# A change to a kernel

A Trainium2 kernel in raw Bass. Each change is traced through the code before it is run; then its result is given, and at the end why.

## The inputs

From the reference program:

~~~python
D_MODEL = 1024
BATCH = 1
SEQ = 1024
DEPTH = 1
HG_HEADS = 8
HG_KEY = 128
HG_VAL = D_MODEL // HG_HEADS
HG_FDIM = HG_HEADS * HG_KEY
HG_VDIM = HG_HEADS * HG_VAL
HG_CHUNK = 64
ATT_GROUPS = ((128, 1), (512, 4), (2048, 16))
N_GROUPS = 3
ATT_HEADS = 8
ATT_HEAD_DIM = 64
ATT_DIM = ATT_HEADS * ATT_HEAD_DIM
ROPE_THETA = 10000.0
N_BRANCH = 2
NORM_EPS = 1e-6
IN_SIZES = (HG_FDIM, HG_FDIM, HG_VDIM, HG_VDIM, 3 * N_GROUPS * ATT_DIM, ATT_DIM, N_BRANCH * D_MODEL)
IN_COLS = HG_FDIM * 2 + HG_VDIM * 2 + 3 * N_GROUPS * ATT_DIM + ATT_DIM + N_BRANCH * D_MODEL
IN_SPLITS = (HG_FDIM, 2 * HG_FDIM, 2 * HG_FDIM + HG_VDIM, 2 * HG_FDIM + 2 * HG_VDIM,
             2 * HG_FDIM + 2 * HG_VDIM + 3 * N_GROUPS * ATT_DIM,
             2 * HG_FDIM + 2 * HG_VDIM + 3 * N_GROUPS * ATT_DIM + ATT_DIM)
kernel_name = "hybrid_hgrn2_dilated_attn_gated_merge"
_drawn_inputs = setup_inputs
def setup_inputs(seed: int = 0) -> dict:
    key = jax.random.key(seed)
    ks = jax.random.split(key, 12)
    x = jax.random.normal(ks[0], (BATCH, SEQ, D_MODEL), jnp.float32)
    offsets = jax.random.randint(ks[1], (BATCH, 1), 0, 4096, dtype=jnp.int32)
    positions = offsets + jnp.arange(SEQ, dtype=jnp.int32)[None, :]
    norm_w = 1.0 + 0.02 * jax.random.normal(ks[2], (DEPTH, D_MODEL), jnp.float32)
    w_in = jax.random.normal(ks[3], (DEPTH, D_MODEL, IN_COLS), jnp.float32) * D_MODEL ** -0.5
    lb_logits = 0.5 * jax.random.normal(ks[4], (DEPTH + 1, HG_FDIM), jnp.float32)
    hgrn_norm_w = 1.0 + 0.02 * jax.random.normal(ks[5], (DEPTH, HG_VAL), jnp.float32)
    w_branch_a = jax.random.normal(ks[6], (DEPTH, HG_VDIM, D_MODEL), jnp.float32) * HG_VDIM ** -0.5
    w_branch_b = jax.random.normal(ks[7], (DEPTH, ATT_DIM, D_MODEL), jnp.float32) * ATT_DIM ** -0.5
    w_out = jax.random.normal(ks[8], (DEPTH, D_MODEL, D_MODEL), jnp.float32) * D_MODEL ** -0.5
    final_norm_w = 1.0 + 0.02 * jax.random.normal(ks[9], (D_MODEL,), jnp.float32)
    return {"x": x, "positions": positions, "norm_w": norm_w, "w_in": w_in, "lb_logits": lb_logits,
            "hgrn_norm_w": hgrn_norm_w, "w_branch_a": w_branch_a, "w_branch_b": w_branch_b,
            "w_out": w_out, "final_norm_w": final_norm_w}
def setup_inputs(seed=0):
    import zlib
    import numpy as np
    out = dict(_drawn_inputs(seed))
    spreads = {}
    factors = {'norm_w': 5.93, 'lb_logits': 3.166, 'hgrn_norm_w': 23.616, 'final_norm_w': 8.113}
    for name, (base, spread) in spreads.items():
        noise = np.random.default_rng([zlib.crc32(name.encode()), seed]).standard_normal(out[name].shape)
        drawn = base * np.exp(spread * noise) if base else spread * noise
        out[name] = __import__('jax').numpy.asarray(drawn.astype(out[name].dtype))
    for name, factor in factors.items():
        out[name] = (out[name] * factor).astype(out[name].dtype)
    return out
~~~

## The kernel

This version passes the check below. Parts that the changes do not touch are left out, as marked.

~~~python
import numpy as np
from contextlib import ExitStack
import concourse.bass as bass
from concourse import mybir
P = 128
D_MODEL = 1024
SEQ = 1024
KT = D_MODEL // P
HEADS = 8
NB = SEQ // P
HALF = SEQ // 2
GROUPS = 3
DILATIONS = (1, 4, 16)
PAIRS = 4
EDIM = 64
HG_CHUNKS = 6
# ... lines 17 to 22 left out
NEG = -1e30
ROPE_THETA = 10000.0
TINY = 2.0 ** -64
def chunk_columns():
    hq, hf, hi, hg = (n * D_MODEL for n in range(4))
# ... lines 28 to 31 left out
    cols = []
# ... lines 33 to 40 left out
def shape_constants():
    s = np.arange(P)[:, None]
    level = np.zeros((2 + len(LEVELS[2:]), P, P), np.float32)
    c = np.arange(64)[None, :]
    level[0] = np.tile((s == 2 * c) | (s == 2 * c + 1), (1, 2))
    level[1] = np.tile(s == 2 * c, (1, 2))
    for j, span in enumerate(LEVELS[2:]):
        t = (c // span) * 2 * span + span + c % span
        level[j + 2] = np.tile((t // (2 * span) == s // (2 * span)) & (s % (2 * span) < span), (1, 2))
    i = np.arange(P)[None, :]
# ... lines 51 to 70 stand in the diff
    u8, i32 = mybir.dt.uint8, mybir.dt.int32
    ACT = mybir.ActivationFunctionType
    ALU = mybir.AluOpType
    ctx = ExitStack()
    with ctx:
        sem = lambda name: ctx.enter_context(nc.semaphore(name))
        top = [0]
        def place(name, shape, dt=f32):
            n = int(np.prod(shape[1:])) * {f32: 4, f32r: 4, i32: 4, bf16: 2, u8: 1}[dt]
            t = nc.alloc_sbuf_tensor_at(name, shape, dt, offset=top[0])
            top[0] += (n + 31) // 32 * 32
            assert top[0] <= nc.sbuf_usable_end // 32 * 32, (name, top[0])
            return t
        top[0] = (nc.sbuf_base + 31) // 32 * 32
        ident = place("ident", [P, P])
        col = place("col", [P, 4])
        norm_w = place("norm_w", [P, KT])
        w_stage = [place(f"w_stage{s}", [P, KT, P]) for s in range(2)]
        w_hi_at = top[0]
        w_hi = [place(f"w_hi{s}", [P, KT, P], f32r) for s in range(2)]
        w_lo = [place(f"w_lo{s}", [P, KT, P], f32r) for s in range(2)]
        top[0] = w_hi_at
# ... lines 93 to 110 stand in the diff
        level_mask = place("level_mask", [P, 6, HALF], u8)
        reset = place("reset", [P, SEQ])
# ... lines 113 to 118 left out
        lf = place("lf", [P, SEQ])
# ... lines 120 to 122 left out
        vv = place("vv", [P, NB, P])
        gg = place("gg", [P, SEQ])
# ... lines 125 to 138 left out
        sq_at = top[0]
        o_rs = place("o_rs", [P, SEQ])
        o_a = place("o_a", [P, SEQ])
        top[0] = sq_at
        sq_lo = place("sq_lo", [P, SEQ], f32r)
        sq_hi = place("sq_hi", [P, SEQ], f32r)
        gate = [place(f"gate{s}", [P, SEQ]) for s in range(2)]
# ... lines 146 to 179 stand in the diff
        ob_lo = place("ob_lo", [P, PAIRS, SEQ], f32r)
        mg_hi = place("mg_hi", [P, KT, SEQ], f32r)
# ... lines 182 to 189 stand in the diff
        br_in = [cos_t, sin_t, zz[0], zz[1]]
        top[0] = phase_base
        yy = place("yy", [P, NB, D_MODEL])
        fnw = part
        z_ps = [ctx.enter_context(nc.psum_tensor(f"z_ps{s}", [P, HALF], f32)) for s in range(2)]
        pa, pb, pc = (ctx.enter_context(nc.psum_tensor(n, [P, 2, HALF], f32)) for n in ("pa", "pb", "pc"))
# ... lines 196 to 201 stand in the diff
        x_loaded = [sem(f"x_loaded{t}") for t in range(NB)]
        ss_act, ss_dve, rms_done, rs_done, xn_done = (sem(n) for n in ("ss_act", "ss_dve", "rms_done", "rs_done", "xn_done"))
# ... lines 204 to 206 left out
        z_made = [sem(f"z_made{s}") for s in range(2)]
        z_taken = [sem(f"z_taken{s}") for s in range(2)]
        mask_done = sem("mask_done")
# ... lines 210 to 217 left out
        ors_done, on_done, oa_done = sem("ors_done"), sem("on_done"), sem("oa_done")
        sq_lo_done, oa_stored = sem("sq_lo_done"), sem("oa_stored")
# ... lines 220 to 227 stand in the diff
        st_made, pt_done, pu_made = sem("st_made"), sem("pt_done"), sem("pu_made")
        ob_taken = sem("ob_taken")
        den_ln, den_done, den_ag, ob_done, ob_stored = sem("den_ln"), sem("den_done"), sem("den_ag"), sem("ob_done"), sem("ob_stored")
# ... lines 231 to 242 left out
        first = lambda i: isinstance(i, int) and i == 0
        def value(eng, v):
            return v if isinstance(v, int) else eng.to_reg(v)
        UNITS = [(g, h, m) for g in range(GROUPS) for h in range(2) for m in range(4 if g < 2 else 2)]
        N_UNITS = len(UNITS)
        UNIT_SLOTS = {1: (0,), 2: (1, 2, 3), 3: (4, 5), 4: (6, 7), 5: (8, 9), 6: (10, 11), 7: (12, 13), 8: (14, 15),
                      9: (16, 17), 10: (18, 19)}
        SUM_AFTER = [1, 3, 5, 7, 9, 11, 13, 15, 16, 17, 18, 19]
# ... lines 251 to 258 stand in the diff
        N_MAX = 2 * GROUPS * NB
        max_count = lambda u: 2 * u if u <= 16 else 32 + 4 * (u - 16)
        def branch_tiles(n):
            return slice(0, HEADS) if n % 2 == 0 else slice(PAIRS * (n // 2 % 2), PAIRS * (n // 2 % 2 + 1))
        def out_stage(c):
            return out_stages[c if c < 6 else c - 6][:]
        max_bank = lambda g, m: pc if (g, m) == (2, 1) else pa
# ... lines 266 to 282 left out
        def _(sp):
# ... lines 284 to 290 left out
            for s, src in ((ident, "c_ident"), (norm_w, "norm_w")):
                sp.dma_start(s[:], d[src]).then_inc(const_in, 16)
# ... lines 293 to 298 left out
            sp.dma_start(pos_in[:].bitcast(i32), d["positions"].to_broadcast([P, SEQ])).then_inc(pos_loaded, 16)
# ... lines 300 to 308 stand in the diff
                        n = i * HG_CHUNKS + c
                        split = value(sp, n + 1)
                        sp.wait_ge(const_in, 32)
                        sp.wait_ge(w_lo_done, split)
                        sp.dma_start(w_stage[c % 2][:], d["w_in"][bass.ds(n + 2, 1)].rearrange("a p k c -> (a p) k c")).then_inc(w_loaded[c % 2], 16)
                    if prev and c == 1:
                        taken = value(sp, i * HG_CHUNKS)
# ... lines 316 to 323 left out
                    if cur and c == 5:
                        taken = value(sp, i * HG_CHUNKS + 5)
# ... lines 326 to 332 left out
            def load_stage(n, s):
                if isinstance(n, int) and n >= N_IN:
# ... lines 335 to 338 left out
                        src = d["w_out"][n - 16]
                    sp.dma_start(w_stage[s][:, 0:src.shape[1], :], src).then_inc(w_loaded[s], 16)
                else:
                    sp.dma_start(w_stage[s][:], d["w_in"][bass.ds(n, 1)].rearrange("a p k c -> (a p) k c")).then_inc(w_loaded[s], 16)
            def attention(i, prev, cur):
                for c in range(AT_CHUNKS):
                    n = N_HG + i * AT_CHUNKS + c
                    if cur:
                        split = value(sp, n + 1)
                        sp.wait_ge(const_in, 32)
                        sp.wait_ge(w_lo_done, split)
                        load_stage(n + 2, c % 2)
                    if first(i) and c == 1:
                        for s in range(2):
                            sp.wait_ge(z_taken[s], N_HG)
                        sp.dma_start(gate_d[1, HEADS - 1], gate[1][:]).then_inc(gate_stored[1], 16)
                        sp.wait_ge(lvl_made, N_UNIT_HG * HEADS)
# ... lines 356 to 361 stand in the diff
                            for s in range(2):
                                sp.wait_ge(gate_stored[s], 16 * HEADS)
# ... lines 364 to 386 stand in the diff
                        sp.wait_ge(ob_done, done)
                        sp.dma_start(o_b_d[bass.ds(i - 1, 1)].rearrange("a p t -> (a p) t"), o_b[:]).then_inc(ob_stored, 16)
            attention(0, False, True)
            with sp.Fori(1, PAIRS - 1) as i:
                attention(i, True, True)
            attention(PAIRS - 1, True, True)
            sp.wait_ge(rope_sum, 6 * PAIRS)
            for t in range(N_BR - 1):
                if t >= 4:
                    sp.wait_ge(br_lo_done, t - 3)
                src = o_a_d[t] if t < HEADS else o_b_d[t - HEADS]
                sp.dma_start(br_in[t % 4][:], src).then_inc(br_loaded[t % 4], 16)
            for j in range(KT):
                n = N_IN + 2 * j
# ... lines 401 to 430 left out
        @block.gpsimd
# ... lines 432 to 468 stand in the diff
                k, hf = u % KT, u // KT
# ... lines 470 to 508 left out
            def level_product(i, j):
# ... lines 510 to 518 left out
                if j == 0:
                    for c in range(NB):
                        q_side = qq[:, P * c:P * c + P].rearrange("p (n two) -> p n two", two=2)[:, :, 1]
# ... lines 522 to 586 left out
            def maxima(i, g, m, h):
                u = 2 * (g * 4 + m) + h
                if max_bank(g, m) is pc:
                    if not first(i):
                        pe.wait_ge(ob_taken, i * N_SUMS)
                elif u >= 2:
                    pe.wait_ge(mx_taken, i * N_MAX + max_count(u - 1))
# ... lines 594 to 608 stand in the diff
            def scores_t(i, u):
# ... lines 610 to 644 stand in the diff
                pe.wait_ge(pt_done, (i - 1) * N_UNITS + u + 1)
                made = (i - 1) * N_SUMS
                for blk, at, n in unit_keys(g, m):
                    for q in range(n):
                        bank = (blk + q) // 4
                        opens = (blk + q) % 4 == 0 and q == (1 if g == 0 and blk else 0)
                        closes = (blk + q) % 4 == 3 and q == 0
# ... lines 652 to 770 left out
        def _(act):
# ... lines 772 to 802 left out
            def take(n, hf, dst, func, **kw):
                act.wait_ge(z_made[hf], n + 1)
                nc.scalar.activation(dst[:, HALF * hf:HALF * (hf + 1)], z_ps[hf][:], func, **kw).then_inc(z_taken[hf], 1)
# ... lines 806 to 878 left out
            def attention(i, prev, cur):
                for slot in range(2 * AT_CHUNKS):
# ... lines 881 to 884 left out
                    if first(i):
# ... lines 886 to 888 left out
                        if slot == 5:
# ... lines 890 to 900 stand in the diff
                        if prev:
# ... lines 902 to 908 stand in the diff
                        act.wait_ge(avt_made, i * 3 + g + 1)
                        for b in range(2):
                            dst = vb[:, g, 4 * b:4 * b + 4, :].rearrange("p c (x e) -> p c x e", e=EDIM)[:, :, 0:3:2, :]
                            nc.scalar.activation(dst, pb[:, b, :].rearrange("p (c x e) -> p c x e", c=4, x=2), ACT.Copy).then_inc(av_taken, 1)
                    if cur:
# ... lines 914 to 934 stand in the diff
                        nc.scalar.activation(cos_t[:], cos_t[:], ACT.Sin).then_inc(sin_done, 1)
                        nc.scalar.activation(sin_t[:], sin_t[:], ACT.Sin).then_inc(sin_done, 1)
                    if prev and slot == (14 if cur else 13):
                        act.wait_ge(ob_taken, i * N_SUMS)
                        nc.scalar.activation(r_den[0:EDIM, :], acc[0][EDIM:P, :], ACT.Ln).then_inc(den_ln, 1)
                        nc.scalar.activation(r_den[EDIM:P, :], acc[1][0:EDIM, :], ACT.Ln).then_inc(den_ln, 1)
                        act.wait_ge(den_ln, 2 * i)
                        nc.scalar.activation(r_den[:], r_den[:], ACT.Exp, scale=-1.0).then_inc(den_done, 1)
                    if prev:
                        for u in UNIT_SLOTS.get(slot, ()):
                            act.wait_ge(st_made, (i - 1) * N_UNITS + u + 1)
                            cols = sum(P * k for _, _, k in unit_keys(UNITS[u][0], UNITS[u][2]))
                            if u >= 2:
                                act.wait_ge(pu_made, (i - 1) * N_UNITS + u - 1)
                            nc.scalar.activation(pt[u % 2][:, 0:cols], pb[:, u % 2, 0:cols], ACT.Exp).then_inc(pt_done, 1)
                    if not cur:
# ... lines 951 to 954 left out
                    if cur and slot == 17:
# ... lines 956 to 962 stand in the diff
                if t == HEADS:
                    act.wait_ge(st_made, (PAIRS - 1) * N_UNITS + 16)
                if t == N_BR - 1:
                    act.wait_ge(ob_done, 2 * PAIRS)
                    src = o_b
# ... lines 968 to 1017 left out
        def _(dve):
# ... lines 1019 to 1193 left out
            with dve.Fori(1, HEADS) as i:
                hgrn(i, True, True)
            def row_max(i, g, m, h):
                u = 2 * (g * 4 + m) + h
# ... lines 1198 to 1204 stand in the diff
                    dve.wait_ge(mask_done, MASKS)
                    if k == 0:
# ... lines 1207 to 1213 stand in the diff
            parts.append(float(np.float32(two_pi - parts[0] - parts[1])))
            magic = 1.5 * 2 ** 23
            lim = float(np.nextafter(np.float32(np.pi), np.float32(0)))
            steps = [0]
            def link(ins):
                steps[0] += 1
                ins.then_inc(rope_step, 1)
# ... lines 1221 to 1246 left out
            def attention(i, prev, cur):
                for slot in range(2 * AT_CHUNKS):
# ... lines 1249 to 1267 left out
                    if first(i):
# ... lines 1269 to 1273 left out
                        if slot == 12:
                            dve.wait_ge(oa_stored, 16 * HEADS)
                            for s in range(2):
                                dve.wait_ge(gate_stored[s], 16 * HEADS)
                    if prev and slot == 0:
                        dve.wait_ge(m_loaded, 16 * i)
                        r4 = m_rows[:, 1, :].rearrange("p (r i) -> p i r", r=4)
                        r16 = m_rows[:, 2, :].rearrange("p (r i) -> p i r", r=16)
# ... lines 1282 to 1321 stand in the diff
                            branch_lo(slot - 2)
                        if slot == 12:
                            branch_w_lo(N_IN + 1)
                        if slot == 13:
                            gated(0, 0)
# ... lines 1327 to 1332 stand in the diff
                            dve.wait_ge(ob_stored, 16 * i - 16)
                        for h in range(2):
                            rows = slice(EDIM * h, EDIM * (h + 1))
                            nc.vector.tensor_tensor(o_b[rows, :], acc[h][rows, :], r_den[rows, :], ALU.mult).then_inc(ob_done, 1)
            def branch_lo(t):
                dve.wait_ge(br_hi_done, t + 1)
                lo, hi = (oa_lo[:, t, :], oa_hi[:, t, :]) if t < HEADS else (ob_lo[:, t - HEADS, :], ob_hi[:, t - HEADS, :])
                src = o_b if t == N_BR - 1 else br_in[t % 4]
                nc.vector.tensor_tensor(lo, src[:], hi.bitcast(f32), ALU.subtract).then_inc(br_lo_done, 1)
            def branch_w_lo(n):
                kt, s = HEADS if n % 2 == 0 else PAIRS, n % 2
                dve.wait_ge(w_hi_done, n + 1)
                ks = branch_tiles(n)
# ... lines 1346 to 1365 left out
            def split_out_lo(n):
                c = n - N_IN - 16
                dve.wait_ge(w_hi_done, n + 1)
                hi, lo = (wq_hi, wq_lo) if c < 2 else (oa_hi, oa_lo)
                cols = slice(P * c, P * c + P)
# ... lines 1371 to 1434 left out
~~~

## The check

Each version is built for the chip and then run in the instruction-level simulator with its race detector on. The run must end, and the outputs must be finite and agree with the reference within bounds. A version can fail by a data race, a semaphore race, a deadlock, NaN or inf, wrong values, a read of memory that it has not written, or a refusal by the build. The simulator fills memory that was never written with NaN and refuses most reads of bytes that still belong to an earlier tile.

## Change 1, to the kernel above

~~~diff
--- before.py
+++ after.py
@@ -51,20 +51,17 @@
     own = np.where(i >= s, 0.0, NEG)
     after = np.where(s >= i, 0.0, NEG)
     same = np.where((i >= s) & (i // 64 == s // 64), 0.0, NEG)
-    mask_t = np.concatenate([own, after, own, same], 1).astype(np.float32)
-    mask_n = np.concatenate([after.T, own.T, same.T], 1).astype(np.float32)
+    mask = np.concatenate([own, after, own, same, same.T], 1).astype(np.float32)
     reset = np.ones((P, SEQ), np.float32)
     reset[:, ::P] = 0.0
     inv = (ROPE_THETA ** (-np.arange(0, EDIM, 2, dtype=np.float32) / np.float32(EDIM))).astype(np.float32)
     sign = np.where(np.arange(P) % EDIM < EDIM // 2, -1.0, 1.0)
     col = np.stack([np.tile(inv, 4), sign, np.full(P, EPS), np.full(P, 1.0 / P)], 1).astype(np.float32)
-    sel = np.zeros((2, 2, P), np.float32)
-    sel[0, 0] = sel[1, 1] = 1.0
     level[:, :, 64:] = level[:, ::-1, 64:]
     return {
         "c_level": np.ascontiguousarray(level.transpose(1, 0, 2)),
-        "c_mask_t": mask_t, "c_mask_n": mask_n, "c_reset": reset, "c_col": col,
-        "c_ident": np.eye(P, dtype=np.float32), "c_sel": sel,
+        "c_mask": mask, "c_reset": reset, "c_col": col,
+        "c_ident": np.eye(P, dtype=np.float32),
     }
 def build(nc, d, out):
     f32, f32r, bf16 = mybir.dt.float32, mybir.dt.float32r, mybir.dt.bfloat16
@@ -93,18 +90,8 @@
         out_stages = w_stage + [place(f"out_stage{s}", [P, KT, P]) for s in range(4)]
         cos_t = place("cos_t", [P, SEQ])
         sin_t = place("sin_t", [P, SEQ])
-        mask_n = place("mask_n", [P, 3 * P])
-        mask_b = place("mask_b", [P, 4 * P], bf16)
+        mask_b = place("mask_b", [P, 5 * P], bf16)
         ident_b = place("ident_b", [P, P], bf16)
-        sel = place("sel", [P, 2, P], f32r)
-        turns_at = top[0]
-        turns = place("turns", [P, SEQ])
-        top[0] = turns_at
-        shift = place("shift", [P, SEQ], f32r)
-        x_ss = place("x_ss", [P, NB])
-        warm = place("warm", [P, 1])
-        x_rms = place("x_rms", [P, NB])
-        x_rs = place("x_rs", [P, NB])
         h_hi = place("h_hi", [P, KT, SEQ], f32r)
         h_lo = place("h_lo", [P, KT, SEQ], f32r)
         phase_base = top[0]
@@ -146,34 +133,39 @@
         top[0] = late_base
         x_in = place("x_in", [P, NB, D_MODEL])
         x_sq = lf
-        level_in, mask_t_in, sel_in = gg, vv, vv
-        pos_in = sin_t
+        x_ss = place("x_ss", [P, NB])
+        warm = place("warm", [P, 1])
+        x_rms = place("x_rms", [P, NB])
+        x_rs = place("x_rs", [P, NB])
+        level_in, mask_in = gg, vv
+        pos_in, turns = sin_t, lf
         top[0] = phase_base
-        q_st = [[None, None], [None, None]]
-        for g, h in ((0, 0), (1, 0), (1, 1), (0, 1)):
-            q_st[g][h] = place(f"q_st{g}{h}", [P, SEQ], f32r)
-        k_dup = [[place(f"k_dup{g}{h}", [P, SEQ], f32r) for h in range(2)] for g in range(2)]
-        k_lo = [[place(f"k_lo{g}{h}", [P, SEQ], f32r) for h in range(2)] for g in range(2)]
-        q_full = place("q_full", [P, SEQ])
-        k_full = [place(f"k_full{h}", [P, SEQ]) for h in range(2)]
+        q_two, q_sh, k_two, k_sh = ([[None, None] for _ in range(GROUPS)] for _ in range(4))
+        sides = {"q_two": q_two, "q_sh": q_sh, "k_two": k_two, "k_sh": k_sh}
+        def place_side(name, g, h):
+            sides[name][g][h] = place(f"{name}{g}{h}", [P, SEQ], f32r if g < 2 else f32)
+        for name, g, h in (("q_two", 0, 0), ("q_two", 1, 0), ("q_two", 0, 1), ("q_sh", 0, 0), ("q_sh", 0, 1), ("q_two", 1, 1), ("q_sh", 1, 0),
+                           ("q_sh", 1, 1), ("k_two", 0, 0), ("k_two", 0, 1), ("k_sh", 0, 0), ("k_sh", 0, 1), ("k_two", 1, 0), ("k_two", 1, 1),
+                           ("k_sh", 1, 0)):
+            place_side(name, g, h)
         zz = [place(f"zz{s}", [P, SEQ]) for s in range(2)]
         z_swap = place("z_swap", [P, SEQ])
-        roped = place("roped", [P, SEQ])
         vb = place("vb", [P, GROUPS, NB, 3 * EDIM])
         m_all = place("m_all", [P, 2 * GROUPS * NB])
-        m_t = place("m_t", [2 * GROUPS * NB, P])
-        junk = place("junk", [P, 2, 2 * P])
         pt_at = top[0]
         pt = [place(f"pt{s}", [P, HALF]) for s in range(2)]
         acc = [place(f"acc{h}", [P, SEQ]) for h in range(2)]
-        s_ag = place("s_ag", [P, SEQ])
-        o_b = s_ag
-        v_t_at = top[0]
-        v_t = place("v_t", [P, SEQ])
+        for name, g, h in (("k_sh", 1, 1), ("q_sh", 2, 0), ("q_sh", 2, 1), ("k_sh", 2, 0), ("k_sh", 2, 1)):
+            place_side(name, g, h)
+        part_at = top[0] - 4 * SEQ
         top[0] = pt_at
         r_den = place("r_den", [P, SEQ])
         top[0] = pt_at
         m_rows = place("m_rows", [2, GROUPS, SEQ])
+        top[0] = pt_at
+        rows_r = place("rows_r", [2, GROUPS, SEQ], f32r)
+        s_ag, o_b, v_t = z_swap, r_den, zz[0]
+        m_t = zz[1][0:2 * GROUPS * NB, 0:P]
         oa_hi, oa_lo = h_hi, h_lo
         top[0] = phase_base
         ob_hi = place("ob_hi", [P, PAIRS, SEQ], f32r)
@@ -182,8 +174,8 @@
         mg_lo = place("mg_lo", [P, KT, SEQ], f32r)
         wq_hi = place("wq_hi", [P, KT, 2 * P], f32r)
         wq_lo = place("wq_lo", [P, KT, 2 * P], f32r)
-        assert top[0] <= v_t_at
-        top[0] = v_t_at
+        assert top[0] <= part_at
+        top[0] = part_at
         part = place("part", [P, SEQ])
         o_stat = place("o_stat", [P, 3, NB])
         g_in = [cos_t, sin_t]
@@ -196,6 +188,7 @@
         gate_d = nc.dram_tensor("gate_d", [2, HEADS, P, SEQ], f32).ap()
         o_a_d = nc.dram_tensor("o_a_d", [HEADS, P, SEQ], f32).ap()
         o_b_d = nc.dram_tensor("o_b_d", [PAIRS, P, SEQ], f32).ap()
+        ag_d = nc.dram_tensor("ag_d", [PAIRS, P, SEQ], f32).ap()
         m_d = nc.dram_tensor("m_d", [PAIRS, 2 * GROUPS * NB, P], f32).ap()
         col_in = sem("col_in")
         const_in, lb_loaded, hg_loaded, pos_loaded, mask_loaded = (sem(n) for n in ("const_in", "lb_loaded", "hg_loaded", "pos_loaded", "mask_loaded"))
@@ -220,8 +213,9 @@
         gate_stored = [sem(f"gate_stored{s}") for s in range(2)]
         rope_step, sin_done = sem("rope_step"), sem("sin_done")
         swapped, rope_a, rope_b, rope_sum = sem("swapped"), sem("rope_a"), sem("rope_b"), sem("rope_sum")
-        qk_hi_done, qk_lo_done, k_dupped = sem("qk_hi_done"), sem("qk_lo_done"), sem("k_dupped")
-        k_padded = sem("k_padded")
+        qk_hi_done, qk_lo_done, q_dupped = sem("qk_hi_done"), sem("qk_lo_done"), sem("q_dupped")
+        padded, row_cleared, rows_in = sem("padded"), sem("row_cleared"), sem("rows_in")
+        ag_stored, ag_loaded = sem("ag_stored"), sem("ag_loaded")
         avt_made, av_taken = sem("avt_made"), sem("av_taken")
         mx_made, mx_taken, mt_made, mt_taken = sem("mx_made"), sem("mx_taken"), sem("mt_made"), sem("mt_taken")
         m_stored, m_loaded, mj_done, shift_done = sem("m_stored"), sem("m_loaded"), sem("mj_done"), sem("shift_done")
@@ -251,8 +245,8 @@
         SUM_SLOTS = {3: (0,), 4: (1,), 5: (2,), 6: (3,), 7: (4,), 8: (5,), 9: (6,), 10: (7, 8), 11: (9, 10), 12: (11,)}
         N_SUMS = len(SUM_AFTER)
         ROPE_STEPS = 16
-        MASKS = 11
-        PADS = 7
+        MASKS = 9
+        PADS = 19
         N_BR = HEADS + PAIRS
         N_UNIT_HG = 2 + len(LEVELS)
         MAX_SLOTS = {8 + u: ((u // 4, u % 4),) for u in range(8)} | {16: ((2, 0), (2, 1))}
@@ -300,9 +294,7 @@
             for s, src in ((reset, "c_reset"), (hgw, "hgrn_norm_w")):
                 sp.dma_start(s[:], d[src]).then_inc(hg_loaded, 16)
             sp.dma_start(level_in[:, 0:6 * P].rearrange("p (m c) -> p m c", c=P), d["c_level"]).then_inc(mask_loaded, 16)
-            sp.dma_start(mask_t_in[:, 0:4, :].rearrange("p a b -> p (a b)"), d["c_mask_t"]).then_inc(mask_loaded, 16)
-            sp.dma_start(sel_in[0:2, 4:6, :], d["c_sel"]).then_inc(mask_loaded, 16)
-            sp.dma_start(mask_n[:], d["c_mask_n"]).then_inc(mask_loaded, 16)
+            sp.dma_start(mask_in[:, 0:5, :].rearrange("p a b -> p (a b)"), d["c_mask"]).then_inc(mask_loaded, 16)
             def hgrn(i, prev, cur):
                 for c in range(HG_CHUNKS):
                     if cur:
@@ -356,6 +348,20 @@
                     if first(i) and c == 4:
                         sp.wait_ge(oa_done, HEADS)
                         sp.dma_start(o_a_d[HEADS - 1], o_a[:]).then_inc(oa_stored, 16)
+                    if prev and c == 0:
+                        if cur:
+                            taken = value(sp, n)
+                            sp.wait_ge(const_in, 32)
+                            for s in range(2):
+                                sp.wait_ge(z_taken[s], taken)
+                            sp.dma_start(ag_d[bass.ds(i - 1, 1)].rearrange("a p t -> (a p) t"), s_ag[:]).then_inc(ag_stored, 16)
+                        shifted = value(sp, 3 * i)
+                        sp.wait_ge(const_in, 32)
+                        sp.wait_ge(shift_done, shifted)
+                        for g in range(GROUPS):
+                            for h in range(2):
+                                dst = q_sh[g][h][EDIM * (1 - h):EDIM * (1 - h) + 1, :]
+                                sp.dma_start(dst.bitcast(f32) if g < 2 else dst, m_rows[h:h + 1, g, :]).then_inc(rows_in, 16)
                     if cur and c == 9:
                         if first(i):
                             sp.wait_ge(oa_stored, 16 * HEADS)
@@ -364,23 +370,36 @@
                         maxed = value(sp, i + 1)
                         sp.wait_ge(const_in, 32)
                         sp.wait_ge(mt_taken, maxed)
-                        sp.dma_start(m_d[bass.ds(i, 1)].rearrange("a m q -> (a m) q"), m_t[:]).then_inc(m_stored, 16)
-                        stored, normed = value(sp, 16 * i + 16), value(sp, 2 * i)
+                        sp.dma_start(m_d[bass.ds(i, 1)].rearrange("a m q -> (a m) q"), m_t).then_inc(m_stored, 16)
+                        stored = value(sp, 16 * i + 16)
                         sp.wait_ge(const_in, 32)
                         sp.wait_ge(m_stored, stored)
                         if prev:
-                            sp.wait_ge(ob_done, normed)
+                            kept = value(sp, 16 * i)
+                            sp.wait_ge(const_in, 32)
+                            sp.wait_ge(ob_stored, kept)
                         sp.dma_start(m_rows[:], m_d[bass.ds(i, 1)].rearrange("a (h g b) q -> (a h) g (b q)", h=2, g=GROUPS)).then_inc(m_loaded, 16)
                     if cur and 1 <= c <= 6:
-                        taken, rotated = value(sp, n), value(sp, i * 6 + c - 1)
+                        taken, rotated = value(sp, n), value(sp, i * 4 + c - 1 if c < 6 else i * 6 + 5)
                         sp.wait_ge(const_in, 32)
                         for s in range(2):
                             sp.wait_ge(z_taken[s], taken)
-                        if c > 1 or not first(i):
+                        if c == 6:
                             sp.wait_ge(rope_sum, rotated)
+                        elif c > 1:
+                            sp.wait_ge(qk_lo_done, rotated)
+                        elif prev:
+                            kept = value(sp, 16 * i)
+                            sp.wait_ge(const_in, 32)
+                            sp.wait_ge(ag_stored, kept)
                         for q in range(4):
                             o = q ^ 1
                             sp.dma_start(z_swap[32 * q:32 * q + 32, :], zz[(c - 1) % 2][32 * o:32 * o + 32, :]).then_inc(swapped, 16)
+                    if prev and cur and c == 7:
+                        rotated = value(sp, i * 6 + 6)
+                        sp.wait_ge(const_in, 32)
+                        sp.wait_ge(rope_sum, rotated)
+                        sp.dma_start(s_ag[:], ag_d[bass.ds(i - 1, 1)].rearrange("a p t -> (a p) t")).then_inc(ag_loaded, 16)
                     if prev and cur and c == 8:
                         done = value(sp, 2 * i)
                         sp.wait_ge(const_in, 32)
@@ -432,37 +451,57 @@
         def _(pool):
             nc.gpsimd.memset(inv128[:].bitcast(f32), 1.0 / P).then_inc(init_done, 1)
             pool.wait_ge(const_in, 32)
-            pool.wait_ge(mask_loaded, 4 * 16)
+            pool.wait_ge(mask_loaded, 2 * 16)
             for m in range(6):
                 src = level_in[:, P * m:P * (m + 1)].rearrange("p (a c) -> p a c", a=1).to_broadcast([P, 4, P])
                 nc.gpsimd.tensor_copy(level_mask[:, m, :].rearrange("p (a c) -> p a c", c=P), src).then_inc(mask_done, 1)
             pool.wait_ge(xt_made, 2 * KT)
             nc.gpsimd.memset(scores[:], 0.0).then_inc(mask_done, 1)
-            nc.gpsimd.tensor_copy(mask_b[:], mask_t_in[:, 0:4, :].rearrange("p a b -> p (a b)")).then_inc(mask_done, 1)
-            nc.gpsimd.memset(sel[:].bitcast(f32), 0.0).then_inc(mask_done, 1)
-            pool.wait_ge(mask_done, 9)
-            nc.gpsimd.tensor_copy(sel[0:2, :, :], sel_in[0:2, 4:6, :]).then_inc(mask_done, 1)
+            nc.gpsimd.tensor_copy(mask_b[:], mask_in[:, 0:5, :].rearrange("p a b -> p (a b)")).then_inc(mask_done, 1)
             nc.gpsimd.tensor_copy(ident_b[:], ident[:]).then_inc(mask_done, 1)
             pool.wait_ge(pv_made, HEADS)
             pool.wait_ge(lvl_made, N_UNIT_HG * HEADS)
-            nc.gpsimd.memset(vb[:], 1.0).then_inc(k_dupped, 1)
+            pads = [0]
+            def pad(part, what):
+                pads[0] += 1
+                nc.gpsimd.memset(part, what).then_inc(padded, 1)
+                pool.wait_ge(padded, pads[0])
+            pad(vb[:], 1.0)
+            def dup_queries(i, g):
+                for h in range(2):
+                    split, copied = value(pool, i * 4 + 2 * g + 1), value(pool, i * 4 + 2 * g + h)
+                    pool.wait_ge(const_in, 32)
+                    pool.wait_ge(qk_hi_done, split)
+                    if not first(i) or g or h:
+                        pool.wait_ge(q_dupped, copied)
+                    own, other = slice(EDIM * h, EDIM * (h + 1)), slice(EDIM * (1 - h), EDIM * (2 - h))
+                    nc.gpsimd.tensor_copy(q_two[g][h][other, :], q_two[g][h][own, :].bitcast(f32)).then_inc(q_dupped, 1)
+            def pad_group(g):
+                for h in range(2):
+                    other, row = slice(EDIM * (1 - h), EDIM * (2 - h)), slice(EDIM * (1 - h), EDIM * (1 - h) + 1)
+                    as_f32 = lambda ap: ap.bitcast(f32) if g < 2 else ap
+                    pad(as_f32(q_sh[g][h][other, :]), 0.0)
+                    pad(as_f32(k_sh[g][h][other, :]), 0.0)
+                    pad(as_f32(k_sh[g][h][row, :]), 1.0)
             pool.wait_ge(oa_done, HEADS)
-            for t in (*k_lo[0], *k_lo[1]):
-                nc.gpsimd.memset(t[:].bitcast(f32), 0.0).then_inc(k_padded, 1)
-            for t in k_full:
-                nc.gpsimd.memset(t[:], 0.0).then_inc(k_padded, 1)
-            pool.wait_ge(rope_step, ROPE_STEPS)
-            nc.gpsimd.memset(shift[:].bitcast(f32), 0.0).then_inc(k_padded, 1)
-            pool.wait_ge(k_padded, PADS)
-            with pool.Fori(0, PAIRS) as i:
+            dup_queries(0, 0)
+            pad_group(0)
+            dup_queries(0, 1)
+            pool.wait_ge(oa_stored, 16 * HEADS)
+            for s in range(2):
+                pool.wait_ge(gate_stored[s], 16 * HEADS)
+            pad_group(1)
+            pad_group(2)
+            assert pads[0] == PADS
+            for i in range(1, PAIRS):
                 for g in range(2):
-                    for h in range(2):
-                        split, copied = value(pool, i * 4 + 2 * g + 2), value(pool, i * 4 + 2 * g + h + 1)
-                        pool.wait_ge(const_in, 32)
-                        pool.wait_ge(qk_hi_done, split)
-                        pool.wait_ge(k_dupped, copied)
-                        own, other = slice(EDIM * h, EDIM * (h + 1)), slice(EDIM * (1 - h), EDIM * (2 - h))
-                        nc.gpsimd.tensor_copy(k_dup[g][h][other, :], k_dup[g][h][own, :].bitcast(f32)).then_inc(k_dupped, 1)
+                    dup_queries(i, g)
+                seen, cleared = value(pool, i * N_UNITS), value(pool, i * 2 - 1)
+                pool.wait_ge(const_in, 32)
+                pool.wait_ge(st_made, seen)
+                nc.gpsimd.memset(q_sh[2][0][EDIM:EDIM + 1, :], 0.0).then_inc(row_cleared, 1)
+                pool.wait_ge(row_cleared, cleared)
+                nc.gpsimd.memset(q_sh[2][1][0:1, :], 0.0).then_inc(row_cleared, 1)
         @block.tensor
         def _(pe):
             def x_transpose(u):
@@ -594,15 +633,17 @@
                 elif not first(i):
                     pe.wait_ge(mx_taken, i * N_MAX)
                 if g == 2:
-                    pe.wait_ge(k_padded, PADS)
+                    pe.wait_ge(padded, PADS)
+                    if not first(i):
+                        pe.wait_ge(row_cleared, i * 2)
                     pe.wait_ge(rope_sum, i * 6 + 6)
                 else:
-                    pe.wait_ge(qk_lo_done, i * 4 + 2 * g + 1)
-                    pe.wait_ge(k_dupped, i * 4 + 2 * g + h + 2)
+                    pe.wait_ge(qk_lo_done, i * 4 + 2 * g + 2)
+                    pe.wait_ge(q_dupped, i * 4 + 2 * g + h + 1)
                 for blk, at, before in max_queries(g, m):
                     lo = blk - 1 if before else blk
                     at += 0 if before or g == 2 else P
-                    q_side, k_side = (q_st[g][h], k_dup[g][h]) if g < 2 else (q_full, k_full[h])
+                    q_side, k_side = (q_two[g][h], k_two[g][h]) if g < 2 else (q_sh[2][h], k_sh[2][h])
                     last = nc.tensor.matmul(max_bank(g, m)[:, h, at:at + P * (blk + 1 - lo)], q_side[:, P * blk:P * blk + P],
                                             k_side[:, P * lo:P * blk + P], start=True, stop=True)
                 last.then_inc(mx_made, 1)
@@ -610,35 +651,26 @@
                 g, h, m = UNITS[u]
                 base = (i - 1) * N_UNITS
                 if u == 0:
-                    pe.wait_ge(shift_done, i)
+                    pe.wait_ge(rows_in, i * 96)
                     pe.wait_ge(av_taken, i * 6)
                 if u >= 2:
                     pe.wait_ge(pt_done, base + u - 1)
                 pe.wait_ge(qk_lo_done, i * 4)
-                pe.wait_ge(k_dupped, i * 4 + 1)
-                pe.wait_ge(k_padded, PADS)
+                pe.wait_ge(q_dupped, i * 4)
+                pe.wait_ge(padded, PADS)
                 pe.wait_ge(rope_sum, i * 6)
                 units = unit_keys(g, m)
                 cols = sum(P * n for _, _, n in units)
                 bank = pb[:, u % 2, 0:cols]
                 twice = lambda ap, n: ap.rearrange("p (a c) -> p a c", a=1).to_broadcast([P, n, ap.shape[1]])
-                mask = twice(mask_b[:, 3 * P:], 4) if g == 2 else mask_b[:, 0:cols] if cols == 3 * P else twice(mask_b[:, 0:2 * P], 2)
+                mask = twice(mask_b[:, 3 * P:4 * P], 4) if g == 2 else mask_b[:, 0:cols] if cols == 3 * P else twice(mask_b[:, 0:2 * P], 2)
                 nc.tensor.matmul(bank, ident_b[:], mask, start=True, stop=False)
-                if g == 2:
-                    row = shift[:].rearrange("p (i r) -> p r i", r=16)[:, 8 * m:8 * m + 8, :]
-                    nc.tensor.matmul(bank, sel[:, h, :], row, start=False, stop=False)
                 for blk, at, n in units:
                     dst = pb[:, u % 2, at:at + P * n]
                     ks, qs = slice(P * blk, P * blk + P), slice(P * blk, P * (blk + n))
-                    if g == 2:
-                        last = nc.tensor.matmul(dst, k_full[h][:, ks], q_full[:, qs], start=False, stop=blk == units[-1][0])
-                        continue
-                    nc.tensor.matmul(dst, k_dup[g][h][:, ks], q_st[g][h][:, qs], start=False, stop=False)
-                    nc.tensor.matmul(dst, k_lo[g][h][:, ks], q_st[g][h][:, qs], start=False, stop=False)
-                    row = shift[:, qs]
-                    if g == 1:
-                        row = shift[:].rearrange("p (n i r) -> p n r i", n=2, r=4)[:, blk % 2:blk % 2 + n, blk // 2, :]
-                    last = nc.tensor.matmul(dst, sel[:, h, :], row, start=False, stop=blk == units[-1][0])
+                    if g < 2:
+                        nc.tensor.matmul(dst, k_two[g][h][:, ks], q_two[g][h][:, qs], start=False, stop=False)
+                    last = nc.tensor.matmul(dst, k_sh[g][h][:, ks], q_sh[g][h][:, qs], start=False, stop=blk == units[-1][0])
                 last.then_inc(st_made, 1)
             def weighted(i, u):
                 g, h, m = UNITS[u]
@@ -890,11 +922,12 @@
                             act.wait_ge(lvl_taken, N_UNIT_HG * HEADS)
                         if slot == 7:
                             act.wait_ge(oa_done, HEADS)
-                        if slot == 12:
-                            act.wait_ge(k_dupped, 1)
+                        if slot == 11:
                             act.wait_ge(oa_stored, 16 * HEADS)
                             for s in range(2):
                                 act.wait_ge(gate_stored[s], 16 * HEADS)
+                        if slot == 12:
+                            act.wait_ge(padded, 1)
                     if cur and slot >= 5 and hf == 1 and slot <= 11:
                         j = (slot - 5) // 2
                         act.wait_ge(rope_sum, i * 6 + j + 1)
@@ -902,7 +935,9 @@
                             act.wait_ge(st_made, (i - 1) * N_UNITS + (8, 16)[j // 2])
                         for h in range(2):
                             rows = slice(EDIM * h, EDIM * (h + 1))
-                            last = nc.scalar.activation((q_st, k_dup)[j % 2][j // 2][h][rows, :], roped[rows, :], ACT.Copy)
+                            last = nc.scalar.activation((q_two, k_two)[j % 2][j // 2][h][rows, :], z_swap[rows, :], ACT.Copy)
+                            if j % 2:
+                                last = nc.scalar.activation(k_sh[j // 2][h][rows, :], z_swap[rows, :], ACT.Copy)
                         last.then_inc(qk_hi_done, 1)
                     if cur and slot in (15, 17, 19):
                         g = (slot - 15) // 2
@@ -914,21 +949,32 @@
                         if c < 6:
                             if not first(i) or c >= 2:
                                 act.wait_ge(rope_sum, i * 6 + c - 1)
-                            take(n, hf, zz[c % 2], ACT.Copy, scale=0.125 if c % 2 == 0 else 1.0)
+                            if prev and slot == 0:
+                                act.wait_ge(avt_made, i * 3)
+                            if prev and slot == 2:
+                                act.wait_ge(m_stored, 16 * i)
+                            r = DILATIONS[c // 2]
+                            w = HALF // r
+                            dst = zz[c % 2][:].rearrange("p (r i) -> p r i", r=r)[:, :, w * hf:w * (hf + 1)]
+                            act.wait_ge(z_made[hf], n + 1)
+                            nc.scalar.activation(dst, z_ps[hf][:].rearrange("p (i r) -> p r i", r=r), ACT.Copy,
+                                                 scale=0.125 if c % 2 == 0 else 1.0).then_inc(z_taken[hf], 1)
                         elif c < 9:
                             g = c - 6
                             act.wait_ge(z_made[hf], n + 1)
-                            if hf == 0 and (g or prev):
+                            if g == 0 and hf == 0:
+                                act.wait_ge(rope_sum, i * 6 + 5)
+                            elif hf == 0:
                                 act.wait_ge(avt_made, i * 3 + g)
-                            if g == 0 and hf == 0 and prev:
-                                act.wait_ge(shift_done, i)
                             r = DILATIONS[g]
                             w = HALF // r
                             dst = v_t[:].rearrange("p (r i) -> p r i", r=r)[:, :, w * hf:w * (hf + 1)]
                             nc.scalar.activation(dst, z_ps[hf][:].rearrange("p (i r) -> p r i", r=r), ACT.Copy).then_inc(z_taken[hf], 1)
                         else:
-                            if prev and hf == 0:
-                                act.wait_ge(ob_stored, 16 * i)
+                            if hf == 0:
+                                act.wait_ge(rope_sum, i * 6 + 6)
+                                if prev:
+                                    act.wait_ge(den_ag, i)
                             take(n, hf, s_ag, ACT.Silu)
                     if first(i) and slot == 3:
                         act.wait_ge(rope_step, ROPE_STEPS)
@@ -956,7 +1002,7 @@
                         act.wait_ge(mt_made, i + 1)
                         if prev:
                             act.wait_ge(m_stored, 16 * i)
-                        nc.scalar.activation(m_t[:], pc[0:2 * GROUPS * NB, 0, 0:P], ACT.Copy, scale=-1.0).then_inc(mt_taken, 1)
+                        nc.scalar.activation(m_t, pc[0:2 * GROUPS * NB, 0, 0:P], ACT.Copy, scale=-1.0).then_inc(mt_taken, 1)
             def branch_hi(t):
                 if t == 0:
                     act.wait_ge(z_made[1], N_IN)
@@ -1198,7 +1244,8 @@
                 todo = max_queries(g, m)
                 for k, (blk, at, before) in enumerate(todo):
                     lo, w = (at, 2 * P) if before else (at if g == 2 else at + P, P)
-                    mask = mask_n[:, 2 * P:] if g == 2 else mask_n[:, 2 * P - w:2 * P]
+                    mask = mask_b[:, 4 * P:] if g == 2 else mask_b[:, 2 * P - w:2 * P]
+                    peaks = max_bank(g, m)[:, h, lo:lo + w]
                     at_m = (h * GROUPS + g) * NB + blk
                     done = max_count(u) + k
                     made, written = value(dve, i * 20 + u + 1), value(dve, i * N_MAX + done - 1)
@@ -1207,7 +1254,7 @@
                         dve.wait_ge(mx_made, made)
                     if not first(i) or done >= 2:
                         dve.wait_ge(mx_taken, written)
-                    nc.vector.tensor_tensor_reduce(out=junk[:, done % 2, 0:w], in0=max_bank(g, m)[:, h, lo:lo + w], in1=mask, scale=1.0, scalar=NEG,
+                    nc.vector.tensor_tensor_reduce(out=peaks, in0=peaks, in1=mask, scale=1.0, scalar=NEG,
                                                        op0=ALU.add, op1=ALU.max, accum_out=m_all[:, at_m:at_m + 1]).then_inc(mx_taken, 1)
             two_pi = 2 * np.pi
             parts = [6.28125, float(np.float32(np.floor((two_pi - 6.28125) * 2 ** 20) / 2 ** 20))]
@@ -1282,40 +1329,39 @@
                         r1 = m_rows[:, 0, :]
                         nc.vector.tensor_tensor(r1.rearrange("p (i r) -> p i r", r=4), r1.rearrange("p (i r) -> p i r", r=4), r4, ALU.min).then_inc(mj_done, 1)
                         dve.wait_ge(mj_done, i)
-                        nc.vector.tensor_tensor(shift[0:2, :].rearrange("p (i r) -> p i r", r=16), r1.rearrange("p (i r) -> p i r", r=16), r16, ALU.min).then_inc(shift_done, 1)
+                        least = rows_r[:, 0, :]
+                        nc.vector.tensor_tensor(least.rearrange("p (i r) -> p i r", r=16), r1.rearrange("p (i r) -> p i r", r=16), r16, ALU.min).then_inc(shift_done, 1)
+                        dve.wait_ge(shift_done, 3 * i - 2)
+                        for g in (1, 2):
+                            nc.vector.tensor_copy(rows_r[:, g, :].rearrange("p (r i) -> p r i", r=DILATIONS[g]), least.bitcast(f32).rearrange("p (i r) -> p r i", r=DILATIONS[g])).then_inc(shift_done, 1)
                     if cur and 4 <= slot <= 14 and hf == 0:
                         j = (slot - 4) // 2
                         dve.wait_ge(swapped, (i * 6 + j + 1) * 64)
-                        nc.vector.tensor_tensor(zz[j % 2][:], zz[j % 2][:], cos_t[:], ALU.mult).then_inc(rope_a, 1)
-                        nc.vector.tensor_tensor(z_swap[:], z_swap[:], sin_t[:], ALU.mult).then_inc(rope_b, 1)
+                        r = DILATIONS[j // 2]
+                        tokens = lambda t: t[:].rearrange("p (r i) -> p r i", r=r)
+                        angle = lambda t: t[:].rearrange("p (i r) -> p r i", r=r)
+                        nc.vector.tensor_tensor(tokens(zz[j % 2]), tokens(zz[j % 2]), angle(cos_t), ALU.mult).then_inc(rope_a, 1)
+                        nc.vector.tensor_tensor(tokens(z_swap), tokens(z_swap), angle(sin_t), ALU.mult).then_inc(rope_b, 1)
                         dve.wait_ge(rope_a, i * 6 + j + 1)
                         dve.wait_ge(rope_b, i * 6 + j + 1)
-                        r = DILATIONS[j // 2]
-                        nat = lambda t: t[:].rearrange("p (i r) -> p i r", r=r)
                         if j >= 4 and prev:
                             dve.wait_ge(st_made, i * N_UNITS)
-                        if j == 5:
-                            if first(i):
-                                dve.wait_ge(k_padded, PADS)
+                        if j >= 4:
                             for h in range(2):
                                 rows = slice(EDIM * h, EDIM * (h + 1))
-                                last = nc.vector.tensor_tensor(k_full[h][rows, :].rearrange("p (r i) -> p i r", r=r),
-                                                               zz[1][rows, :].rearrange("p (i r) -> p i r", r=r),
-                                                               z_swap[rows, :].rearrange("p (i r) -> p i r", r=r), ALU.add)
+                                dst = (q_sh, k_sh)[j % 2][2][h]
+                                last = nc.vector.tensor_tensor(dst[rows, :], zz[j % 2][rows, :], z_swap[rows, :], ALU.add)
                             last.then_inc(rope_sum, 1)
                         else:
-                            dst = roped if j < 4 else q_full
-                            nc.vector.tensor_tensor(dst[:].rearrange("p (r i) -> p i r", r=r), nat(zz[j % 2]), nat(z_swap), ALU.add).then_inc(rope_sum, 1)
+                            nc.vector.tensor_tensor(z_swap[:], zz[j % 2][:], z_swap[:], ALU.add).then_inc(rope_sum, 1)
                     if cur and 5 <= slot <= 11 and hf == 1:
                         j = (slot - 5) // 2
                         dve.wait_ge(qk_hi_done, i * 4 + j + 1)
-                        if first(i) and j == 1:
-                            dve.wait_ge(k_padded, PADS)
                         g = j // 2
                         for h in range(2):
                             own, other = slice(EDIM * h, EDIM * (h + 1)), slice(EDIM * (1 - h), EDIM * (2 - h))
-                            dst, hi = (q_st[g][h][other, :], q_st[g][h]) if j % 2 == 0 else (k_lo[g][h][own, :], k_dup[g][h])
-                            last = nc.vector.tensor_tensor(dst, roped[own, :], hi[own, :].bitcast(f32), ALU.subtract)
+                            dst, hi = (q_sh[g][h][own, :], q_two[g][h]) if j % 2 == 0 else (k_two[g][h][other, :], k_two[g][h])
+                            last = nc.vector.tensor_tensor(dst, z_swap[own, :], hi[own, :].bitcast(f32), ALU.subtract)
                         last.then_inc(qk_lo_done, 1)
                     if not cur:
                         if 2 <= slot <= N_BR:
@@ -1327,6 +1373,8 @@
                             branch_w_lo(N_IN + 2)
                     if prev and slot == (16 if cur else 14):
                         dve.wait_ge(den_done, i)
+                        if cur:
+                            dve.wait_ge(ag_loaded, 16 * i)
                         nc.vector.tensor_tensor(r_den[:], r_den[:], s_ag[:], ALU.mult).then_inc(den_ag, 1)
                         dve.wait_ge(den_ag, i)
                         if not isinstance(i, int) or i > 1:
~~~

### Trace

1. The hunks, in order.
 - Constants: masks merge into `c_mask` (5 blocks); `c_sel` goes.
 - Placement: `mask_n`, `sel`, `shift` and `turns` go; `x_ss`..`x_rs` move behind `x_in`; `turns` is `lf`.
 - Attention buffers: `q_two/q_sh/k_two/k_sh`; aliases `s_ag=z_swap`, `o_b=r_den`, `v_t=zz[0]`, `m_t` in `zz[1]`, `rows_r` over `m_rows`; part moved.
 - DRAM `ag_d`; semaphores `padded`, `q_dupped`, `row_cleared`, `rows_in`, `ag_stored`, `ag_loaded`; MASKS 9, PADS 19.
 - SP: mask load; at c==0 an `ag_d` store and six row DMAs; new waits for `m_rows` and the swaps; `ag_d` reload at c==7.
 - Pool: mask copies, pads, query copies, row clears.
 - PE: `maxima` and `scores_t` with new operands and waits.
 - ACT: hi copies, permuted takes, `s_ag` waits, `m_t`.
 - DVE: in-place maximum, `rows_r`, RoPE in permuted order, lo parts, `ag_loaded`.

2. Mask counts. Pool makes 6 level copies, the `scores` memset, `mask_b` and `ident_b`: 9, equal to MASKS. SP gives `mask_loaded` two DMAs, and Pool waits `2 * 16`. `mask_in[:, 0:5, :]` is 640 columns, the width of `mask_b`. The maximum reads `mask_b[:, 2*P-w:2*P]`: own then after, which are symmetric to the former `after.T, own.T`, since after.T is own and own.T is after. Do the blocks then stand in the right order? Formerly columns 0..127 held `after.T` and 128..255 `own.T`. `after.T[s,i]` is 0 where i>=s, equal to `own`; `own.T` equals `after`. The order agrees.

3. Pads. `vb` is one; `pad_group` gives 2 heads × 3 = 6 per group; three groups make 18. The total is 19, PADS, and Pool waits on each. Single-row `memset` calls at partition 0 or 64 follow the block memset by that wait. PE waits `padded` >= 19 before reading group 2 and before any score. Closed.

4. Maximum. `out=peaks, in0=peaks` puts the result into PSUM as f32, with `mask_b` in SBUF as the second input. The Trainium skill's PSUM page allows VectorE one tensor input from PSUM and a 4-byte write, so the form is legal. The bank was already ordered by `mx_made` and `mx_taken`.

5. Query copies. For i=0 the waits are `qk_hi_done` 1 for g=0 and 3 for g=1, with `q_dupped` 1, 2, 3 in between. `maxima` waits `i*4+2*g+h+1`, the count after its own copy. For i=1, ACT overwrites `q_two[0]` only after `st_made` (i-1)*20+8, so the scores of the older pair are past. Closed.

6. `zz` and `z_swap` sharing. For i=1, ACT's first take into `zz[0]` waits `avt_made` 3, and into `zz[1]` waits `m_stored` 16. The first swap into `z_swap` waits `ag_stored` 16. The Silu write waits `rope_sum` i*6+6 and `den_ag` i. The reload at c==7 waits `rope_sum` 12. These close for pairs 1..3.

7. Does `br_in[2]`, which is `zz[0]`, meet a late reader? After the last `attention`, SP waits only `rope_sum` 24 and then loads `br_in[t % 4]`. In pair 3 PE still transposes `v_t`, now `zz[0]`, for group 2, after ACT's slot 17 take. SP's `mt_taken` 4 comes from ACT's slot 17 tail. Whether PE's group 2 transposes precede `mt_made` is decided in left-out lines, so a race here is possible, not shown.

8. Rows. DVE increments `shift_done` three times per pair: once for `least`, then groups 1 and 2 after `shift_done` 3*i-2. SP waits 3*i, then sends six DMAs of 16, so `rows_in` rises by 96 per call. `pt` shares those bytes, but its first write waits `st_made`, and unit 0 waits `rows_in`. In trip order the bytes are safe.

9. How often does that SP block run? The condition is `if prev and c == 0`. SP's printed calls are `attention(0, False, True)`, `sp.Fori(1, PAIRS - 1)` with i=1 and 2, and `attention(PAIRS - 1, True, True)`. With PAIRS=4 the block runs for i=1, 2, 3, and `rows_in` reaches 288.

10. How much does PE ask for? `scores_t(i, u)` uses `base = (i - 1) * N_UNITS`, so pair i-1 is scored in trip i; pair 3 is scored with i=4. `if u == 0: pe.wait_ge(rows_in, i * 96)` then wants 384. ACT and DVE have `if not cur` branches for that trip, and ACT's `t == HEADS` branch waits `st_made` at `(PAIRS - 1) * N_UNITS + 16`, so the trip does take place. Formerly `shift_done`, raised by DVE, gated it, so SP needed no fourth call.

11. Could SP make a fourth call later? The lines after `attention(PAIRS - 1, True, True)` are unchanged and printed: the `rope_sum` wait, then the loop over t up to 10. Lines 401 to 430 are left out, but they come after that loop. The loop waits `br_lo_done` 1..7 for t=4..10. DVE makes `branch_lo(t)` at slot t+2, so the seventh comes at slot 8, and it waits `br_hi_done` 7 from ACT.

12. ACT's `if prev` block in slot 1 waits `st_made` 61 for unit 0, and slots 2..10 wait for units 1..19. PE cannot raise 61 without `rows_in` 384. The lines that place `branch_hi` are left out, and a few of them might come before slot 1's wait. `branch_hi(8)`, however, needs `st_made` 76, and the last branch tile needs `ob_done` 8, so nothing can finish without these rows. With ACT held at slot 1, seven hi parts are not reached when they run slot by slot. SP then sits in its loop, short of any later call, and the cycle is SP → `br_lo_done` → ACT → `st_made` → PE → `rows_in` → SP.

13. Other places. `pool` now unrolls trips 1..3, and `row_cleared` reaches i*2 as PE expects. The final multiplication at slot 14 skips `ag_loaded` when `cur` is false, matching the absent reload, since `s_ag` still holds the Silu of pair 3.

14. Weighing. The fourth set of rows has no printed issuer before the loop that depends on it, and this holds on every schedule. The possible `zz[0]` overlap of step 7 rests on unseen order, though it would be reached a little earlier. The forecast is that the run stalls in the last attention trip, with PE waiting for 384 on `rows_in` and 288 delivered.

Verdict before the run: it deadlocks (chance of passing: 6 in 100).

### Result

The version read memory that it had not written, or went out of bounds.

~~~text
RuntimeError: Attempt to read data for sbuf tensor m_rows_140 (id: 97) accessed memory that's potentially conflicting with
  - rows_r_141 (line 77, 
~~~

## Trying a fix

The message, cut after `rows_r_141 (line 77,`, refuses a read of `m_rows_140` on bytes that now belong to `rows_r_141`. Change 1 places `rows_r` at `pt_at` over `m_rows`. DVE writes all three groups there and raises `shift_done` to 3 * i. SP waits for that, then sends a row of `m_rows` to `q_sh`, the line at fault. The repair here names the new owner as source, with a float32 view so the DMA does not cast. Steps 9 to 12 also hold: SP delivers 288 on `rows_in`, and the trip with i=4 needs 384. Calling `attention(PAIRS, True, False)` before the branch loads issues only the missing rows. For step 7's possible overlap of `v_t` with `br_in[2]`, SP must also wait for the twelfth `avt_made`.

~~~diff
--- before.py
+++ after.py
@@ -362,5 +362,5 @@
                             for h in range(2):
                                 dst = q_sh[g][h][EDIM * (1 - h):EDIM * (1 - h) + 1, :]
-                                sp.dma_start(dst.bitcast(f32) if g < 2 else dst, m_rows[h:h + 1, g, :]).then_inc(rows_in, 16)
+                                sp.dma_start(dst.bitcast(f32) if g < 2 else dst, rows_r[h:h + 1, g, :].bitcast(f32)).then_inc(rows_in, 16)
                     if cur and c == 9:
                         if first(i):
@@ -410,4 +410,6 @@
                 attention(i, True, True)
             attention(PAIRS - 1, True, True)
+            attention(PAIRS, True, False)
+            sp.wait_ge(avt_made, 3 * PAIRS)
             sp.wait_ge(rope_sum, 6 * PAIRS)
             for t in range(N_BR - 1):
~~~

The DMA now reads the tile that DVE wrote, with equal dtypes on both sides. The fourth call waits for `shift_done` 12, which needs only `m_loaded` 64, already issued, and brings `rows_in` to 384. The `avt_made` wait needs only trip 3 on PE. The main risk is a further fault in the new placements, such as `part` over `k_sh[2][1]` or `o_b` under `mg_lo`, whose writers stand partly in left-out lines. A pass is more likely than not. Chance of passing: 64 in 100.

The patched version passed the check.

The pass confirms the source tile and the fourth call together; no hunk was tested alone, and it was not run on a chip. The renamed source quiets the check without moving a byte; the fourth call supplies absent rows. "needs only `m_loaded` 64" is false: `shift_done` 12 also needs `mj_done` 4, `shift_done` 10 and DVE's trip 3. "needs only trip 3 on PE" is false too: the `avt_made` wait also needs ACT's `v_t` writes. It holds back every branch load, though only `br_in[2]` is `v_t`.

## Why change 1 failed

The first rule comes from the check's text: most reads of bytes that belong to another tile are refused, even when they hold the wanted data. Before the change `m_rows` was read under its own name and the result went to `shift`, a separate tile. By the code a chip would read the right rows: checker only (not run on a chip).

The second rule, by the code, is that a wait for at least a count ends only if the increments reach it. Before the change DVE raised `shift_done` in the last trip itself, so SP needed no fourth call there.

The trace in hindsight. Step 8 went wrong. It ended "In trip order the bytes are safe", testing order and amount but not the name used by the read, although step 1 had noted `rows_r` over `m_rows`.

Step 14 ranked the stall first, yet the conflicting read comes in trip i=1 and the stall only at i=4.

The count in steps 9 and 10 holds by the printed lines; no run showed the stall itself, because the refusal came first and the patched version already makes the fourth call. Step 7's suspicion points at `br_in[2]`, and the patched version adds `sp.wait_ge(avt_made, 3 * PAIRS)` for it. Whether that overlap could occur rests on left-out lines of PE, and no run without the wait reached that point, so its need is not shown. `br_in[3]` is `zz[1]`, which holds `m_t` and which step 7 left unvisited; SP already waits for `m_stored` 64 at `c == 9` of trip i=3, so it needs no further wait for the store that reads `m_t`.

To carry over. When a change places a second tensor at the offset of an existing one and writes through it, check under which name each later read, DMA sources included, takes those bytes; order alone does not satisfy this checker. When it moves an increment to another engine, count the trips of that engine too.
